# A change to a kernel

A Trainium2 kernel in raw Bass. Each change is traced through the code before it is run; then its result is given, and at the end why.

## The inputs

From the reference program:

~~~python
D_MODEL = 1024
BATCH = 1
SEQ = 256
DEPTH = 2
CHUNK = 64
BRANCH_W = 512
N_BRANCH = 3
EPS = 1e-6
SG_BLOCK = 128
SG_GROUPS = 4
SG_GROUP_W = BRANCH_W // SG_GROUPS
MLA_HEADS = 8
MLA_NOPE = 64
MLA_ROPE = 32
MLA_QK = MLA_NOPE + MLA_ROPE
MLA_V = 64
MLA_Q_RANK = 256
MLA_KV_RANK = 128
ROPE_THETA = 10000.0
Q_BLOCK = 128
GLA_HEADS = 4
GLA_DK = 64
GLA_DV = 128
GLA_GATE_RANK = 16
GLA_TAU = 16.0
SPLITS = (BRANCH_W, BRANCH_W, BRANCH_W,
          MLA_Q_RANK, MLA_KV_RANK, MLA_ROPE, MLA_HEADS * MLA_V,
          GLA_HEADS * GLA_DK, GLA_HEADS * GLA_DK, GLA_HEADS * GLA_DV,
          GLA_GATE_RANK, GLA_HEADS * GLA_DV,
          N_BRANCH * D_MODEL)
IN_COLS = sum(SPLITS)
DEPTH_2 = 1
HEAD_DIM = 64
GRID_W = 64
N_MEM = 256
NA_HEADS = 6
NA_WIN_ROWS = 8
NA_WIN_COLS = 16
ML_HEADS = 4
ML_CHUNK = 64
GDN_HEADS = 6
GDN_CHUNK = 64
CONV_K = 5
N_DIR = 2
XA_HEADS = 4
XA_HEAD_DIM = D_MODEL // XA_HEADS
D_FF = 4 * D_MODEL
NA_WIDTH = NA_HEADS * HEAD_DIM
def setup_inputs(seed=0):
    out = dict(first_inputs(seed))
    for name, value in second_inputs(seed + 1).items():
        if name != "x":
            out[name + "_2"] = value
    return out
def setup_inputs(seed=0):
    import zlib
    import numpy as np
    out = dict(_drawn_inputs(seed))
    spreads = {}
    factors = {'sg_ln_g': 8.0,
     'sg_ln_b': 8.0,
     'sg_b': 7.864,
     'mla_cq_g': 8.0,
     'mla_ckv_g': 8.0,
     'mla_q_g': 8.0,
     'mla_k_g': 8.0,
     'gla_o_g': 5.069,
     'norm_mix_w_2': 3.162,
     'na_rel_bias_2': 8.0,
     'ml_i_bias_2': 64.0,
     'ml_norm_w_2': 28.445,
     'gdn_norm_w_2': 8.0,
     'norm_xa_w_2': 8.0,
     'norm_mem_w_2': 8.0,
     'norm_ffn_w_2': 11.812,
     'norm_out_w_2': 8.13}
    for name, (base, spread) in spreads.items():
        noise = np.random.default_rng([zlib.crc32(name.encode()), seed]).standard_normal(out[name].shape)
        drawn = base * np.exp(spread * noise) if base else spread * noise
        out[name] = jnp.asarray(drawn.astype(out[name].dtype))
    for name, factor in factors.items():
        out[name] = (out[name] * factor).astype(out[name].dtype)
    return out
~~~

## The kernel

This version passes the check below. Parts that the changes do not touch are left out, as marked.

~~~python
from contextlib import ExitStack
import numpy as np
import concourse.bass as bass
from concourse import mybir
from concourse.alu_op_type import AluOpType as ALU
F32 = mybir.dt.float32
F32R = mybir.dt.float32r
I32 = mybir.dt.int32
I8 = mybir.dt.int8
ACT = mybir.ActivationFunctionType
X = mybir.AxisListType.X
P = 128
S = 256
T = S // P
D = 1024
KD = D // P
BANK = 512
# ... lines 18 to 24 left out
COL_CQ, COL_CKV, COL_KR, COL_ZB = 1536, 1792, 1920, 1952
COL_QC, COL_KC, COL_VC, COL_GC, COL_ZC, COL_GATE = 2464, 2720, 2976, 3488, 3504, 4016
MH, MQK, NOPE, ROPE = 8, 96, 64, 32
# ... lines 28 to 31 left out
SLOTS1 = [(COL_CQ, 416, 1), (COL_U, 512, 1), (COL_V, 512, 1), (COL_Z, 512, 1), (COL_ZB, 512, 1),
# ... lines 33 to 35 left out
BRANCH_SCALE = (0.5, 0.25, 0.5)
# ... lines 37 to 42 left out
NH, HD, GW = 6, 64, 64
MLH = 4
# ... lines 45 to 55 left out
CHUNKS = 4
# ... lines 57 to 62 left out
def bc(ap, pos, n):
    dims = [list(d) for d in ap.ap]
    dims.insert(pos, [0, n])
    return bass.AP(tensor=ap.tensor, offset=ap.offset, ap=dims)
def build(nc, A, out):
    ctx = ExitStack()
    with ctx:
        def sb(name, shape, dt=F32):
            return ctx.enter_context(nc.sbuf_tensor(name, shape, dt))
        sems = {}
        made = {}
        def ev(name):
            if name not in sems:
                sems[name] = ctx.enter_context(nc.semaphore(name))
            return sems[name]
# ... lines 78 to 87 left out
        hT = sb("hT", [P, 2, KD, S], F32R)
# ... lines 89 to 91 left out
        proj_all = sb("proj", [P, T * COL_GATE])
        arena = sb("arena", [P, ARENA_W])
        arena_r = nc.alloc_sbuf_tensor_at("arena_r", [P, ARENA_W], F32R, offset=nc.sbuf_base - 4 * ARENA_W)
        tiny = sb("tiny", [P, 544])
        ident = sb("ident", [P, P])
# ... lines 97 to 111 left out
        ssum = sb("ssum", [P, 16])
# ... lines 113 to 118 left out
        def at(where, off, *shape):
            n = int(np.prod(shape))
            ap = where[:, off:off + n]
            if len(shape) == 1:
                return ap
            names = "abcde"[:len(shape)]
            return ap.rearrange("p (%s) -> p %s" % (" ".join(names), " ".join(names)),
                                **dict(zip(names[1:], shape[1:])))
        proj = at(proj_all, 0, T, COL_GATE)
        gate = at(arena, 0, 3 * KD, S)
        RA, RB, RC, PB = 6144, 9216, 13312, 17408
        qk = at(arena, RA, T, 2 * MH, MQK)
        sc = at(arena, RA, 3, 1024)
# ... lines 132 to 137 stand in the diff
        sgwT = at(arena, PB + 512, 4, P)
        ln_g = at(arena, PB + 1024, 512)
        ln_b = at(arena, PB + 1536, 512)
        wuq = at(arena, PB + 2048, 2, MH * MQK)
        wukv = at(arena, PB + 3584, 1024)
        qk_g = at(arena, PB + 4608, 2, MQK)
        o_g = at(arena, PB + 4800, GDV)
        wgu = at(arena, PB + 4928, 256)
        rows = at(arena, PB + 5952, P)
# ... lines 147 to 157 left out
        flag = sb("flag", [P, 1])
# ... lines 159 to 254 left out
        def open_bank(pe, name, n=1):
            while turn[0] % 8 + n > 8 or held & set(range(turn[0] % 8, turn[0] % 8 + n)):
                turn[0] += 1
            b = turn[0] % 8
            turn[0] += n
            for lead, use in sorted({last[c] for c in range(b, b + n) if last[c]}):
                pe.wait_ge(bank_free[lead], use)
            uses[b] += 1
            for c in range(b, b + n):
                last[c] = (b, uses[b])
            assert name not in where, name
            where[name] = (b, uses[b])
            return bank_view(b, n)
        def bank_view(b, n):
            return psum[:, b, :] if n == 1 else psum[:, b:b + n, :].rearrange("p b n -> p (b n)")
        def filled(ins, name):
            ins.then_inc(bank_full[where[name][0]], 1)
        def full(eng, name, n=1):
            b, u = where[name]
            eng.wait_ge(bank_full[b], u)
            return bank_view(b, n)
        def copied(eng, *names):
            for b in sorted({where[n][0] for n in names}):
                eng.wait_ge(bank_free[b], max(where[n][1] for n in names if where[n][0] == b))
        def free(name):
            return bank_free[where[name][0]], where[name][1]
# ... lines 281 to 284 left out
        def w_cols(w, c0, n, more=False):
            rows_ = KD // CHUNKS
            for c in range(CHUNKS):
                src = w[c * rows_ * P:(c + 1) * rows_ * P, c0:c0 + n].rearrange("(k p) n -> p k n", p=P)
                if more:
                    i = len(chunks) - CHUNKS + c
                    parts, k, width = chunks[i]
                    chunks[i] = (parts + [(width, n, src)], k, width + n)
                else:
                    chunks.append(([(0, n, src)], rows_, n))
# ... lines 295 to 302 left out
        def plain(view):
            return view.bitcast(F32)
# ... lines 305 to 335 left out
        def _(pe):
            mm = nc.tensor.matmul
            turn_ = nc.tensor.transpose
# ... lines 339 to 377 left out
            def hold(names):
                banks = [open_bank(pe, n) for n in names]
                held.update(where[n][0] for n in names)
                return banks
            def let_go(names):
                held.difference_update(where[n][0] for n in names)
# ... lines 384 to 387 left out
            def cols_steps(tag, lhs, parts=1):
                names = [(*tag, t, q) for t in range(T) for q in range(parts)]
                banks = dict(zip(names, hold(names)))
                for c in range(CHUNKS):
# ... lines 392 to 405 left out
                    else:
                        slot_done((*tag, T - 1, parts - 1))
                        let_go(names)
                    yield c
            def gemm_cols(tag, lhs, parts=1, after={}):
                run(cols_steps(tag, lhs, parts), after)
# ... lines 412 to 436 left out
            def rows_T_steps(tag, rhs, n, ready, pair=2):
                names = [(*tag, g) for g in range(4)]
                banks = hold(names)
# ... lines 440 to 460 left out
                let_go(names)
# ... lines 462 to 464 left out
            def T_steps(tag, rhs, tiles=4):
                names = [(*tag, g) for g in range((tiles + 1) // 2)]
                banks = hold(names)
                for c in range(CHUNKS):
# ... lines 469 to 479 left out
                    else:
                        slot_done(names[-1])
                        let_go(names)
                    yield c
            def gemm_T(tag, rhs, tiles=4, after={}):
                run(T_steps(tag, rhs, tiles), after)
# ... lines 486 to 488 left out
            filled(turn_(b[:, 0:R_MIX], rows[0:R_MIX, :], ident[0:R_MIX, 0:R_MIX]), "norm_cols")
            pe.wait_ge(ev("x_in"), 16 * T)
            for g in range(4):
                b = open_bank(pe, ("x0", g))
                for k in range(2):
                    for t in range(T):
                        c = t * D + (2 * g + k) * P
                        m = turn_(b[:, k * S + t * P:k * S + (t + 1) * P], xn[:, c:c + P], ident[:, :])
                filled(m, ("x0", g))
            for l in range(DEPTH):
                def p1(i, after={}):
                    gemm_cols(("p1", l, i), hT, parts=SLOTS1[i][2], after=after)
                def gates(i):
                    gemm_T(("gate", l, i), hT)
                x_parts[:] = [KD * l, CHUNKS]
                p1(0)
                if l == 0:
                    pe.wait_ge(ev("rows_in"), 16 * N_ROWS_DMA)
                    b = open_bank(pe, "cols")
                    turn_(b[:, 0:R_END], rows[0:R_END, :], ident[0:R_END, 0:R_END])
                    filled(turn_(b[:, P:P + 48], gate_rows[0:48, :], ident[0:48, 0:48]), "cols")
# ... lines 510 to 512 left out
                for t in range(T):
                    b = open_bank(pe, ("cT", l, t))
                    for k in range(3):
                        m = turn_(b[:, k * P:(k + 1) * P], cn[:, t, k * P:(k + 1) * P], ident[:, :])
# ... lines 517 to 534 left out
                for t in range(T):
                    for g in range(4):
                        b = open_bank(pe, ("qkT", l, t, g))
                        for k in range(4):
                            m = turn_(b[0:MQK, k * P:(k + 1) * P], qk[:, t, 4 * g + k, :], ident[:, :])
# ... lines 540 to 542 left out
                for j, (t, h0, hn) in enumerate(SC):
                    n = P * (t + 1)
                    b = open_bank(pe, ("sc", l, j), 2)
                    for h in range(hn):
                        m = mm(b[:, h * n:(h + 1) * n], qkT[0:MQK, h0 + h, t * P:(t + 1) * P], qkT[0:MQK, MH + h0 + h, 0:n],
# ... lines 548 to 551 left out
                for t in range(T):
                    m = turn_(b[0:GRANK, t * P:(t + 1) * P], proj[:, t, COL_GC:COL_GC + GRANK], ident[:, :])
                filled(m, ("glrT", l))
                pe.wait_ge(ev("const_ready"), 2)
                gates(0)
# ... lines 557 to 559 left out
                    m = mm(b[:, t * 256:(t + 1) * 256], glrT[0:GRANK + 1, t * P:(t + 1) * P], wgu[0:GRANK + 1, :], start=True, stop=True)
                filled(m, ("gg", l))
                gates(1)
                for j in range(3):
                    pe.wait_ge(ev("p_ready"), 3 * l + j + 1)
                    for q in range(2):
                        b = open_bank(pe, ("pT", l, j, q))
                        for k in range(4):
                            m = turn_(b[:, k * P:(k + 1) * P], sc[:, j, (4 * q + k) * P:(4 * q + k + 1) * P], ident[:, :])
# ... lines 569 to 582 stand in the diff
                    for t in range(T):
                        m = mm(b[:, t * 256:(t + 1) * 256], mat, gl_la[:, t, :], start=True, stop=True)
                    filled(m, (name, l))
                b = open_bank(pe, ("gdec", l), 2)
                for n in range(1, 3):
                    r = CH * (n % 2)
                    for pr in range(2):
                        c = BANK * (n - 1) + pr
# ... lines 591 to 597 stand in the diff
                    for k in range(4):
                        m = turn_(b[:, k * P:(k + 1) * P], gl_qk[:, t, k * P:(k + 1) * P], ident[:, :])
                    filled(m, ("gqkT", l, t))
                b = open_bank(pe, ("sgT", l))
                for g in range(4):
                    m = turn_(b[:, g * P:(g + 1) * P], sgw[:, g, :], ident[:, :])
                filled(m, ("sgT", l))
                copied(pe, ("p1", l, 7, 0, 0), ("p1", l, 7, 1, 0))
                b = open_bank(pe, ("gu", l), 2)
                for n in range(3):
                    r = CH * (n % 2)
                    for h in range(GH):
                        o = 64 * (h % 2)
                        c = (n % 2) * BANK + (n // 2) * 256 + (h // 2) * P
                        m = mm(b[o:o + 64, c:c + P], gl_ks[r:r + CH, n // 2, h * 64:(h + 1) * 64],
                               proj[r:r + CH, n // 2, COL_VC + h * P:COL_VC + (h + 1) * P], start=True, stop=True)
# ... lines 614 to 623 left out
                gates(4)
                pe.wait_ge(ev("vn_ready"), l + 1)
                pe.wait_ge(ev("sgw_ready"), l + 1)
                for t in range(T):
                    b = open_bank(pe, ("sv", l, t))
                    for g in range(4):
                        m = mm(b[:, g * P:(g + 1) * P], sgwT[:, g, :], proj[:, t, COL_V + g * P:COL_V + (g + 1) * P],
# ... lines 631 to 634 left out
                for t in range(T):
                    b = open_bank(pe, ("go", l, t), 2)
                    for h in range(GH):
                        c = BANK * (h % 2) + (h // 2) * P
                        mm(b[:, c:c + P], gl_att[:, t, 2 * (h % 2) + h // 2, :], proj[:, t, COL_VC + h * P:COL_VC + (h + 1) * P],
                           start=(h < 2), stop=True, skip_group_check=True)
                    for pr in range(GH // 2):
                        for n in range(max(1, 2 * t), 2 * t + 2):
                            r = CH * (n % 2)
                            for z in range(2):
                                o, c = 64 * z, BANK * z + pr * P
                                m = mm(b[r:r + CH, c:c + P], gl_qkT[o:o + 64, pr, n * CH:(n + 1) * CH],
                                       gl_st[o:o + 64, n - 1, pr, :], start=False, stop=True, skip_group_check=True)
                    filled(m, ("go", l, t))
                def turn_branch(i):
                    if i == 1:
                        copied(pe, ("sv", l, 0), ("sv", l, 1))
                    else:
                        pe.wait_ge(ev(f"y{i}_ready"), l + 1)
                    c0 = (COL_ZB, COL_U, COL_ZC)[i]
                    for t in range(T):
                        b = open_bank(pe, ("yT", l, i, t))
                        for k in range(4):
                            m = turn_(b[:, k * P:(k + 1) * P], proj[:, t, c0 + k * P:c0 + (k + 1) * P], ident[:, :])
                        filled(m, ("yT", l, i, t))
# ... lines 660 to 666 stand in the diff
                turn_branch(2)
                branch(1)
                branch(2)
                gemm_rows_T(("wo", l), hT, KD, lambda k: pe.wait_ge(ev("mlo_ready"), 4 * l + k // 2 + 1))
            def turns(name, pieces, rows_=P):
                b = open_bank(pe, name)
                for k, piece in enumerate(pieces):
                    m = turn_(b[0:rows_, k * P:(k + 1) * P], piece, ident[:, :])
# ... lines 675 to 685 left out
            def p2(i, after={}):
                gemm_cols(("p2", i), hT, 2, after)
# ... lines 688 to 690 left out
            gemm_T(("cv", 0), hT, 3)
            gemm_T(("cv", 1), hT, 3, {0: squares_sum(2), 3: rms_row(2)})
            gemm_T(("cv", 2), hT, 3)
# ... lines 694 to 717 left out
            def memory_rows():
# ... lines 719 to 721 left out
                for q, src in enumerate((ml_g, ml_bl)):
                    for d in range(2):
                        for t in range(T):
                            c = ((q * 2 + d) * 2 + t) * P
                            m = turn_(b[0:MLH, c:c + P], src[:, t, d * 4:d * 4 + 4], ident[:, :])
# ... lines 727 to 773 left out
            def memory_maxima():
                pe.wait_ge(ev("mlm_ready"), 1)
                b = open_bank(pe, "mlcol")
                for q in range(3):
                    for t in range(T):
                        for d in range(2):
                            c = (q * 2 + t) * 8 + d * 4
                            m = turn_(b[:, c:c + 4], ml_max[0:MLH, q, d, t * P:(t + 1) * P], ident[0:MLH, 0:MLH])
# ... lines 782 to 991 left out
            mixed = rows_T_steps(("wo2",), y2T, KD, lambda k: pe.wait_ge(ev("lo_made"), SPLITS1 * DEPTH + 2 * (1 + k // 3 if k < 5 else 3)))
# ... lines 993 to 1022 left out
            pe.wait_ge(ev("lo_made"), SPLITS1 * DEPTH + 6 + XH)
# ... lines 1024 to 1035 left out
        def _(dve):
            V = nc.vector
            def v(ins, name="dve"):
                done(dve, ins, name)
# ... lines 1040 to 1048 left out
            def weights_lo(n):
                for _ in range(n):
# ... lines 1051 to 1053 left out
                    V.tensor_tensor(chunk_view(ring_lo, RAW, c), chunk_view(ring, RAW, c), plain(chunk_view(ring_hi, RING_HI, c)),
                                    ALU.subtract).then_inc(ev("wlo_ready"), 1)
# ... lines 1056 to 1090 left out
            hi_seen = [0]
            def low(name, b, dst_lo, dst_hi, scale):
                hi_seen[0] += 1
                dve.wait_ge(ev("hi_made"), hi_seen[0])
                ins = V.scalar_tensor_tensor(out=dst_lo, in0=b, scalar=scale, in1=plain(dst_hi), op0=ALU.mult, op1=ALU.subtract)
                ins.then_inc(*free(name)[:1], 1)
                dve.wait_ge(*free(name))
                v(V.memset(flag[:, :], 0.0), "lo_made")
# ... lines 1099 to 1112 left out
            for l in range(DEPTH):
# ... lines 1114 to 1132 left out
                def gates(i):
                    for g in range(2):
                        n = ("gate", l, i, g)
                        b = full(dve, n).rearrange("p (a b) -> p a b", a=2)
                        c = 4 * i + 2 * g
                        v(V.tensor_tensor(gate[:, c:c + 2, :], b, bc(rx_row[:, :], 1, 2), ALU.mult), free(n))
# ... lines 1139 to 1142 left out
                for t in range(T):
                    v(V.tensor_scalar(cn[:, t, 0:256], proj[:, t, COL_CQ:COL_CQ + 256], rout[:, t:t + 1], None, ALU.mult))
                for t in range(T):
                    ins = V.tensor_scalar(cn[:, t, 256:384], proj[:, t, COL_CKV:COL_CKV + 128], rout[:, 2 + t:3 + t], None,
# ... lines 1147 to 1158 left out
                for t in range(T):
                    v(V.tensor_copy(qk[:, t, MH:2 * MH, NOPE:MQK], bc(proj[:, t, COL_KR:COL_KR + ROPE], 1, MH)),
                      "kr_ready" if t else "dve")
                weights_lo(2)
                uv = proj[:, :, 0:1024]
                th = at(tmp, 0, T, 1024)
# ... lines 1165 to 1171 left out
                zz = proj[:, :, COL_Z:COL_Z + 512]
                tz = at(tmp, 2048, T, 512)
# ... lines 1174 to 1177 left out
                qk2 = at(arena, RA, 2 * T * MH, MQK)
                for t in range(T):
                    dve.wait_ge(ev("qsq_ready"), 2 * l + t + 1)
                    v(V.tensor_reduce(ssq[:, 16 * t:16 * t + 16], at(tmp, t * 16 * MQK, 16, MQK), X, ALU.add))
# ... lines 1182 to 1185 left out
                for t in range(T):
                    q2 = qk2[:, 2 * MH * t:2 * MH * (t + 1), :]
                    v(V.tensor_tensor(q2, q2, bc(rout[:, 2 * MH * t:2 * MH * (t + 1)], 2, MQK), ALU.mult))
                    weights_lo(1)
                for t in range(T):
                    for z in range(2):
                        dst = qk[:, t, z * MH:(z + 1) * MH, :]
                        v(V.tensor_tensor(dst, dst, bc(qk_g[:, z, :], 1, MH), ALU.mult))
# ... lines 1194 to 1196 left out
                n = 2 * MH * HALF
                for t in range(T):
                    x1, x2 = qk[:, t, :, NOPE:NOPE + HALF], qk[:, t, :, NOPE + HALF:MQK]
                    cos, sin = bc(trig[:, 0, t, :], 1, 2 * MH), bc(trig[:, 1, t, :], 1, 2 * MH)
                    r = [at(tmp, k * n, 2 * MH, HALF) for k in range(4)]
# ... lines 1202 to 1205 left out
                    v(V.tensor_tensor(x1, r[0], r[1], ALU.subtract))
# ... lines 1207 to 1209 left out
                for t in range(T):
                    v(V.bn_stats(stat[:, t, 0:6], proj[:, t, COL_V:COL_V + 512]))
# ... lines 1212 to 1214 left out
                for t in range(T):
                    vt = proj[:, t, COL_V:COL_V + 512]
                    v(V.tensor_scalar(vt, vt, stat[:, t, 6:7], rout[:, t:t + 1], ALU.subtract, ALU.mult))
                weights_lo(1)
                vb = proj[:, :, COL_V:COL_V + 512]
                v(V.tensor_tensor(vb, vb, bc(ln_g, 1, T), ALU.mult))
                v(V.tensor_tensor(vb, vb, bc(ln_b, 1, T), ALU.add), "vn_ready")
                ub = proj[:, :, 0:512]
# ... lines 1223 to 1225 left out
                for j, (t, h0, hn) in enumerate(SC):
# ... lines 1227 to 1231 left out
                    v(V.tensor_tensor(s3, s3, bc(smax[:, 0:hn], 2, n), ALU.subtract), "s_ready")
                    if j:
                        weights_lo(1)
                gates(0)
                weights_lo(1)
                for j, (t, h0, hn) in enumerate(SC):
# ... lines 1238 to 1240 left out
                    v(V.tensor_reduce(ssum[:, t * MH + h0:t * MH + h0 + hn], s3, X, ALU.add))
                v(V.reciprocal(ssum[:, :], ssum[:, :]))
                weights_lo(1)
                n = ("gg", l)
                dve.wait_ge(ev("gln_ready"), l + 1)
                b = full(dve, n).rearrange("p (t n) -> p t n", t=T)
                v(V.tensor_scalar(gl_la, b, 0.0, None, ALU.min), free(n))
                v(V.tensor_tensor(gl_la, gl_la, gl_b, ALU.subtract), "la_ready")
                weights_lo(2)
                gates(1)
                weights_lo(2)
# ... lines 1252 to 1267 stand in the diff
                    dve.wait_ge(ev("const_ready"), 2)
                qc, kc = proj[:, :, COL_QC:COL_QC + 256], proj[:, :, COL_KC:COL_KC + 256]
                dve.wait_ge(ev("ge_ready"), l + 1)
                v(V.scalar_tensor_tensor(out=gl_qk[:, :, 0:256], in0=gl_e, scalar=GDK ** -0.5, in1=qc, op0=ALU.mult,
                                         op1=ALU.mult))
                v(V.tensor_tensor(gl_qk[:, :, 256:512], gl_e2, kc, ALU.mult))
                b = full(dve, ("gbl", l)).rearrange("p (t n) -> p t n", t=T)
                v(V.tensor_tensor(gl_b, b, gl_b, ALU.subtract), free(("gbl", l)))
# ... lines 1276 to 1281 stand in the diff
                b = full(dve, ("gu", l), 2)
                v(V.tensor_copy(gl_st[:, 0, :, :], b[:, 0:256].rearrange("p (a n) -> p a n", a=2)))
                for n in range(1, 3):
                    for pr in range(2):
                        c = 2 * (n - 1) + pr
                        c0 = (n % 2) * BANK + (n // 2) * 256 + pr * P
                        ins = V.scalar_tensor_tensor(out=gl_st[:, n, pr, :], in0=gl_st[:, n - 1, pr, :], scalar=gdec[:, c:c + 1],
                                                     in1=b[:, c0:c0 + P], op0=ALU.mult, op1=ALU.add)
                        v(ins, free(("gu", l)) if (n, pr) == (2, 1) else "dve")
# ... lines 1291 to 1302 left out
                gates(4)
                weights_lo(2)
                for t in range(T):
                    n = ("sv", l, t)
                    b = full(dve, n)
                    for g in range(4):
                        u = proj[:, t, g * P:(g + 1) * P]
# ... lines 1310 to 1313 left out
                for t in range(T):
                    n = ("go", l, t)
                    b = full(dve, n, 2).rearrange("p (z n) -> p z n", z=2)
                    o4 = gl_o[:, t, :].rearrange("p (h z n) -> p z h n", h=2, z=2)
                    for z in range(2):
                        ins = V.tensor_copy(o4[:, z, :, :], b[:, z, 0:256].rearrange("p (h n) -> p h n", h=2))
                        v(ins, free(n) if z else "dve")
                def low_branch(i):
                    for t in range(T):
# ... lines 1323 to 1329 stand in the diff
                weights_lo(1)
                rsqrt(8)
                o3 = at(arena, RC, 8, P)
                v(V.tensor_tensor(o3, o3, bc(rout[:, 0:8], 2, P), ALU.mult))
                v(V.tensor_tensor(o3, o3, bc(o_g, 1, 8), ALU.mult))
                v(V.tensor_tensor(zc, zc, gl_o, ALU.mult), "y2_ready")
                weights_lo(1)
                low_branch(1)
                gates(5)
                weights_lo(4)
                def low_merged(q):
                    m = merged[:, 2 * q:2 * q + 2, :]
                    dve.wait_ge(ev("mhi_ready"), 4 * l + q + 1)
                    v(V.scalar_tensor_tensor(out=hT[:, 1, 2 * q:2 * q + 2, :], in0=m, scalar=0.5, in1=plain(hT[:, 0, 2 * q:2 * q + 2, :]),
                                             op0=ALU.mult, op1=ALU.subtract), "mlo_ready")
                for i in range(3):
                    g = BRANCHES[i]
                    for q in range(4):
                        n = ("br", l, i, q)
                        c = KD * g + 2 * q
                        gt = gate[:, c:c + 2, :].rearrange("p a b -> p (a b)")
# ... lines 1351 to 1360 left out
                    if i == 0:
                        low_branch(2)
# ... lines 1363 to 1395 left out
            def decay_logs():
# ... lines 1397 to 1400 left out
                v(V.scalar_tensor_tensor(out=sp[:, :, 0:8], in0=sp[:, :, 0:8], scalar=0.0, in1=spl[:, :, 0:8], op0=ALU.min,
                                         op1=ALU.subtract), "lfg_ready")
                v(V.tensor_scalar(beta, beta, 0.5, 0.5, ALU.mult, ALU.add))
            z2 = proj2[:, :, K_GDZ:K_GDZ + 384]
            def memory_scales():
# ... lines 1406 to 1408 left out
                for t in range(T):
                    v(V.tensor_scalar(mem_diag[:, t, :], ident[:, :], rout[:, t:t + 1], None, ALU.mult), "diag_ready" if t else "dve")
            def memory_low(g):
                b = full(dve, ("memT", g))
                dve.wait_ge(ev("memhi_ready"), 2 * g + 2)
                for k in range(2):
                    c = 2 * g + k
                    v(V.scalar_tensor_tensor(out=hT[:, 1, c, :], in0=b[:, k * S:(k + 1) * S], scalar=cols[:, R_MEM + c:R_MEM + c + 1],
                                             in1=plain(hT[:, 0, c, :]), op0=ALU.mult, op1=ALU.subtract), free(("memT", g)) if k else "dve")
# ... lines 1418 to 1431 left out
            def running_maxima():
                copied(dve, "mlrow")
                v(V.memset(ml_m[0:MLH, :, :], 0.0))
                for j in range(4):
                    for d in range(2):
                        n = j if d == 0 else 3 - j
                        src, dst = ml_row[0:MLH, 0, d, n * CH:(n + 1) * CH], ml_max[0:MLH, 0, d, n * CH:(n + 1) * CH]
                        if d:
                            src, dst = src[:, ::-1], dst[:, ::-1]
                        v(V.tensor_tensor_scan(dst, src, src, ml_m[0:MLH, d, j:j + 1], ALU.max, ALU.max))
                        e = n * CH + (0 if d else CH - 1)
                        v(V.tensor_tensor(ml_m[0:MLH, d, j + 1:j + 2], ml_max[0:MLH, 0, d, e:e + 1], ml_row[0:MLH, 1, d, e:e + 1], ALU.add))
                for q in range(2):
                    for d in range(2):
                        src = ml_m[0:MLH, d, q:q + 4]
                        if d:
                            src = src[:, ::-1]
                        dst = ml_max[0:MLH, 1 + q, d, :].rearrange("p (a b) -> p a b", a=4)
                        v(V.tensor_copy(dst, bc(src, 2, CH)), "mlm_ready" if (q, d) == (1, 1) else "dve")
            def decay_differences(t):
                for d in range(2):
# ... lines 1453 to 1455 left out
                    v(V.tensor_tensor(gd_att[:, t, d, :, :], b, bc(c, 2, CH), ALU.subtract), free(n))
# ... lines 1457 to 1486 left out
            def mlstm_decays():
                for t in range(T):
                    for d in range(2):
                        n = ("mrow", t, d)
                        b = full(dve, n)[:, 0:MLH * CH].rearrange("p (h n) -> p h n", h=MLH)
                        v(V.tensor_tensor(ml_p[:, t, d, :, :], bc(ml_g[:, t, d * 4:d * 4 + 4], 2, CH), b, ALU.subtract), free(n))
# ... lines 1493 to 1495 left out
                v(V.tensor_tensor(ml_e[:, 0, :, :], ml_col[:, 1, :, :], ml_col[:, 0, :, :], ALU.subtract))
                v(V.scalar_tensor_tensor(out=ml_e[:, 1, :, :], in0=ml_b, scalar=-1.0, in1=ml_col[:, 0, :, :], op0=ALU.mult,
                                         op1=ALU.subtract))
# ... lines 1499 to 1828 left out
            for i in range(16):
# ... lines 1830 to 1836 left out
                v(V.tensor_tensor(h1T[:, 1, 2 * i:2 * i + 2, :], h1[:, i % 4, :, :], plain(h1T[:, 0, 2 * i:2 * i + 2, :]),
                                  ALU.subtract), "h1_ready")
# ... lines 1839 to 1853 left out
        def _(act):
            AC = nc.scalar.activation
            def a(ins, name="act"):
                done(act, ins, name)
            def residual_hi(tag, g0, *gs, dst_r=hT):
                for g in gs:
                    copied(act, (*tag, g))
                    for k in (2 * g, 2 * g + 1):
                        a(AC(dst_r[:, 0, k, :], xT[:, k, :], ACT.Copy, scale=cols[:, g0 + k:g0 + k + 1]), "xhi_ready")
# ... lines 1863 to 1866 left out
            def weights_hi(n=CHUNKS):
                for _ in range(n):
                    c = hi_next[0]
                    hi_next[0] += 1
                    act.wait_ge(ev(f"raw_full{c % RAW}"), landed(c))
                    if c >= RING_HI:
                        act.wait_ge(*release[c - RING_HI])
                    AC(chunk_view(ring_hi, RING_HI, c), chunk_view(ring, RAW, c), ACT.Copy).then_inc(ev("whi_ready"), 1)
            def memory_high(g):
                b = full(act, ("memT", g))
                for k in range(2):
                    c = 2 * g + k
                    a(AC(hT[:, 0, c, :], b[:, k * S:(k + 1) * S], ACT.Copy, scale=cols[:, R_MEM + c:R_MEM + c + 1]), "memhi_ready")
            def high(name, dst, shape, scale=1.0):
                b = full(act, name).rearrange("p (a b) -> p a b", a=shape)
                a(AC(dst, b, ACT.Copy, scale=scale), "hi_made")
            def copy_out(name, dst, n, shape=None, scale=1.0, func=ACT.Copy, rows_=P, banks=1):
                b = full(act, name, banks)[0:rows_, 0:n]
                if shape:
                    b = b.rearrange("p (a b) -> p a b", a=shape)
                a(AC(dst, b, func, scale=scale), free(name))
            act.dma_start(rows[R_NORM:R_MIX, :], A["norm_g"].rearrange("l (k p) -> (l k) p", p=P)).then_inc(ev("norm_in"), 16)
            for l in range(DEPTH):
                def p1(i):
                    c0, n, parts = SLOTS1[i]
                    n //= parts
                    for t in range(T):
                        for q in range(parts):
                            copy_out(("p1", l, i, t, q), proj[:, t, c0 + q * n:c0 + (q + 1) * n], n, scale=rx[:, t:t + 1])
                def gates(i):
                    for g in range(2):
                        copied(act, ("gate", l, i, g))
                        for c in (4 * i + 2 * g, 4 * i + 2 * g + 1):
                            o = 3 * KD * l + c
                            a(AC(gate[:, c, :], gate[:, c, :], ACT.Tanh, scale=0.5, bias=gate_b[:, o:o + 1]), "gate_ready")
                if l:
                    weights_hi(2)
                    residual_hi(("wo", l - 1), R_NORM + KD * l, 0, 1, 2, 3)
                    weights_hi(2)
                else:
                    residual_hi(("x0",), R_NORM, 0, 1)
                    weights_hi(1)
                    residual_hi(("x0",), R_NORM, 2)
                    weights_hi(1)
                    residual_hi(("x0",), R_NORM, 3)
                    weights_hi(2)
                squares()
                weights_hi(6)
                act.wait_ge(ev("rx_ready"), l + 1)
                p1(0)
                for t in range(T):
                    a(AC(tmp[:, 0:256], proj[:, t, COL_CQ:COL_CQ + 256], ACT.Square, accum_out=ssq[:, 4 + t:5 + t]))
                for t in range(T):
                    a(AC(tmp[:, 0:128], proj[:, t, COL_CKV:COL_CKV + 128], ACT.Square, accum_out=ssq[:, 6 + t:7 + t]),
# ... lines 1921 to 1925 left out
                weights_hi(1)
                p1(1)
                weights_hi(4)
                p1(2)
                a(AC(at(tmp, 0, T, 1024), proj[:, :, 0:1024], ACT.Square), "uvsq_ready")
                weights_hi(2)
                act.wait_ge(ev("uvarg_ready"), l + 1)
                a(AC(tmp[:, 0:2048], tmp[:, 0:2048], ACT.Tanh, scale=GELU_C), "uvtanh_ready")
                weights_hi(1)
                p1(3)
                a(AC(at(tmp, 2048, T, 512), proj[:, :, COL_Z:COL_Z + 512], ACT.Tanh, scale=0.5), "ztanh_ready")
                weights_hi(2)
                for t in range(T):
                    for h in range(2):
                        copy_out(("uq", l, t, h), qk[:, t, 4 * h:4 * h + 4, :], 384, shape=4)
                        n = ("ukv", l, t, h)
                        b = full(act, n).rearrange("p (h n) -> p h n", h=4)
                        a(AC(qk[:, t, MH + 4 * h:MH + 4 * h + 4, 0:NOPE], b[:, :, 0:NOPE], ACT.Copy))
                        a(AC(mv[:, t, h * 256:(h + 1) * 256].rearrange("p (h n) -> p h n", h=4), b[:, :, NOPE:2 * NOPE], ACT.Copy),
# ... lines 1945 to 1948 left out
                    a(AC(at(tmp, t * 16 * MQK, 16, MQK), qk[:, t, :, :], ACT.Square), "qsq_ready")
                    weights_hi(1)
                weights_hi(1)
                p1(4)
                weights_hi(4)
                p1(5)
                weights_hi(4)
                p1(6)
                weights_hi(1)
                for t in range(T):
                    a(AC(glrT[0:32, t * P:(t + 1) * P], ones[0:32, :], ACT.Copy))
                for t in range(T):
                    for g in range(4):
                        copy_out(("qkT", l, t, g), qkT[0:MQK, 4 * g:4 * g + 4, t * P:(t + 1) * P], BANK, shape=4, rows_=MQK)
                weights_hi(3)
                p1(7)
                for j in range(3):
                    copy_out(("sc", l, j), sc[:, j, :], 1024, scale=MQK ** -0.5, banks=2)
                weights_hi(1)
                copy_out(("glrT", l), glrT[0:GRANK, :], S, rows_=GRANK)
                weights_hi(1)
                for j in range(3):
                    act.wait_ge(ev("s_ready"), 3 * l + j + 1)
                    a(AC(sc[:, j, :], sc[:, j, :], ACT.Exp), "p_ready")
                    if j:
                        weights_hi(1)
                gates(0)
                weights_hi(1)
# ... lines 1977 to 1979 left out
                a(AC(flat, flat, ACT.Exp, scale=-1.0))
                a(AC(flat, flat, ACT.Ln, bias=1.0), "gln_ready")
                weights_hi(3)
                gates(1)
                for j in range(3):
                    for q in range(2):
                        copy_out(("pT", l, j, q), pT[:, j, 4 * q:4 * q + 4, :], BANK, shape=4)
                weights_hi(4)
                gates(2)
                a(AC(at(tmp, 1024, T, 512), proj[:, :, COL_ZB:COL_ZB + 512], ACT.Tanh, scale=0.5))
                a(AC(at(tmp, 2048, T, 512), proj[:, :, COL_ZC:COL_ZC + 512], ACT.Tanh, scale=0.5), "zb_ready")
                weights_hi(1)
                copy_out(("gb", l), flat, BANK)
                a(AC(gl_e, gl_b, ACT.Exp, scale=1.0 / GTAU))
                a(AC(gl_e2, gl_b, ACT.Exp, scale=-1.0 / GTAU), "ge_ready")
                b = full(act, ("gdec", l), 2).rearrange("p (z n) -> p z n", z=2)[:, :, 0:2]
# ... lines 1996 to 2002 stand in the diff
                gates(3)
                weights_hi(4)
                gates(4)
                def branch_hi(i):
# ... lines 2007 to 2013 stand in the diff
                weights_hi(4)
                full(act, ("br", l, 0, 3))
                branch_hi(2)
                weights_hi(4)
                weights_hi(3)
                for q in range(4):
                    act.wait_ge(ev("merged_ready"), 4 * l + q + 1)
                    a(AC(hT[:, 0, 2 * q:2 * q + 2, :], merged[:, 2 * q:2 * q + 2, :], ACT.Copy, scale=0.5), "mhi_ready")
                weights_hi(2)
                weights_hi(4)
            def p2(i):
                for t in range(T):
                    for q in range(2):
                        c = SLOTS2T[i] + q * 260
                        copy_out(("p2", i, t, q), proj2[:, t, c:c + 260], 260, scale=rx[:, t:t + 1])
            def conv_centre(p):
                copied(act, ("cv", p // 2, p % 2))
                for j in range(3 * (p // 2) + 2 * (p % 2), 3 * (p // 2) + 2 + p % 2):
                    c = R_CONV + 18 + j
                    a(AC(conv[:, j, :], gd_th[:, j, :], ACT.Copy, scale=cols[:, c:c + 1]), "tap_ready")
            def conv_tanh(q):
                act.wait_ge(ev("conv_done"), 3 * q + 3)
                a(AC(gd_th[:, 3 * q:3 * q + 3, :], conv[:, 3 * q:3 * q + 3, :], ACT.Tanh, scale=0.5), "convtanh_ready")
            mix = DEPTH * LAYER_CHUNKS
            def hi_until(c):
                weights_hi(mix + c - hi_next[0])
# ... lines 2040 to 2066 left out
            a(AC(at(arena, PC, 640), at(arena, PC, 640), ACT.Copy, scale=0.5), "w_ready")
            p2(0)
            hi_until(20)
            a(AC(beta, proj2[:, :, K_GDB:K_GDB + 12], ACT.Tanh, scale=0.5))
            hi_until(21)
            a(AC(zt, proj2[:, :, K_GDZ:K_GDZ + 384], ACT.Tanh, scale=0.5), "zt_ready")
# ... lines 2073 to 2077 left out
            a(AC(spl, spl, ACT.Exp, scale=-1.0))
            a(AC(spl, spl, ACT.Ln, bias=1.0), "spln_ready")
            copy_out(("gT", 0, 0), gd[:, 0, 0:384], 384)
            copy_out(("gT", 1, 0), gd[:, 1, 0:384], 384)
            p2(1)
            copy_out(("gT", 0, 1), gd[:, 0, 384:768], 384)
            copy_out(("gT", 1, 1), gd[:, 1, 384:768], 384)
# ... lines 2085 to 2088 left out
            copy_out("cum", cum, 80)
            hi_until(26)
            copy_out(("gT", 0, 2), gd[:, 0, 768:1152], 384)
            copy_out(("gT", 1, 2), gd[:, 1, 768:1152], 384)
            a(AC(ot, proj2[:, :, C_MLO:C_MLO + 256], ACT.Tanh, scale=0.5), "ot_ready")
# ... lines 2094 to 2098 left out
            def turned_keys(t):
                for q in range(2):
                    copy_out(("gqT", t, q), gd_T[:, 3 * q:3 * q + 3, t * P:(t + 1) * P], 384, shape=3)
            def turned_scaled_keys(t):
                for d in range(2):
                    copy_out(("gkT", t, d), gd_kbT[:, t, d, :, :], 384, shape=3)
# ... lines 2105 to 2108 left out
            def turned_memory_heads(t):
                n = ("mlT", t)
                b = full(act, n).rearrange("p (k n) -> p k n", k=4)
                a(AC(ml_T[:, 0:2, t * P:(t + 1) * P], b[:, 0:2, :], ACT.Copy))
                a(AC(ml_T[:, 2:4, t * P:(t + 1) * P], b[:, 2:4, :], ACT.Copy, scale=HD ** -0.5), free(n))
# ... lines 2114 to 2126 left out
            copy_out("mlrow", ml_row[0:MLH, :, :, :].rearrange("p q d n -> p (q d n)"), 1024, rows_=MLH, banks=2)
# ... lines 2128 to 2133 left out
            def inverse_start(t):
                for d in range(2):
                    copy_out(("inv0", t, d), gd_inv[0][:, t, d, :, :], 384, shape=6)
            def inverse_level(k, t):
                for d in range(2):
                    copy_out(("tx", k, t, d), gd_x[:, t, d, :, :], 384, shape=6)
            def turned_window_heads(t):
                copy_out(("naT", t, 0), na_T[:, 0:3, t * P:(t + 1) * P], 384, shape=3, scale=HD ** -0.5)
                copy_out(("naT", t, 1), na_T[:, 3:6, t * P:(t + 1) * P], 384, shape=3)
            def window_exp(t, z):
# ... lines 2144 to 2149 left out
                AC(rtmp[:, 31:32], na_sum[:, 0:1], ACT.Copy).then_inc(free(("nas", t, z))[0], 1)
            def delta_factors(t):
                for d in range(2):
                    copy_out(("gu2", t, d), gd_u[:, t, d, :, :], 384, shape=6)
                for d in range(2):
                    n = ("gw", t, d)
                    b = full(act, n, 2).rearrange("p (r n) -> p r n", r=2)[:, :, 0:3 * CH].rearrange("p r (q n) -> p r q n", q=3)
                    a(AC(gd_wk[:, t, d, :, :].rearrange("p q (r n) -> p r q n", r=2), b, ACT.Copy), free(n))
            def turned_weights(t):
                for q in range(3):
                    i = 12 * t + 4 * q
                    copy_out(("napT", t, q), na_pT[:, i:i + 4, :], BANK, shape=4)
            def memory_k(i):
                for g in range(2):
                    copy_out(("xk", i, g), xk_T[:, i, g * BANK:(g + 1) * BANK], BANK)
            def memory_v(i):
                for t in range(T):
                    copy_out(("xv", i, t, 0), x_v[:, t, i * BANK:(i + 1) * BANK], BANK)
            def high_mixed(name, k0, k1):
                for t in range(T):
                    n = ("yT2", name, t)
                    b = full(act, n)[:, 0:(k1 - k0) * P].rearrange("p (a b) -> p a b", a=k1 - k0)
                    a(AC(y2T[:, 0, k0:k1, t * P:(t + 1) * P], b, ACT.Copy), "hi_made")
# ... lines 2173 to 2176 left out
            copy_out("mlcol", ml_col[:, :, :, :].rearrange("p q t n -> p (q t n)"), 48)
# ... lines 2178 to 2277 left out
        def _(pool):
# ... lines 2279 to 2316 left out
            def layer_vectors(l):
                if l:
                    pool.wait_ge(ev("y2_ready"), l)
                for dst, src in ((sgw, A["sg_w"][l].rearrange("g i j -> i g j")),
# ... lines 2321 to 2329 left out
                    pool.dma_start(dst, src).then_inc(ev("layer_in"), 16)
            def second_vectors():
                pool.wait_ge(ev("y2_ready"), DEPTH)
                for dst, src in ((ml_w, across(A["ml_norm_w_2"][0], 256)), (gd_w, across(A["gdn_norm_w_2"][0], 384)),
                                 (if_b[:, 0:8], across(A["ml_i_bias_2"][0], 8)), (if_b[:, 8:16], across(A["ml_f_bias_2"][0], 8)),
                                 (dt_b, across(A["gdn_dt_bias_2"][0], 12)), (a_log, across(A["gdn_a_log_2"][0], 12))):
                    pool.dma_start(dst, src).then_inc(ev("second_in"), 16)
            def relative_bias(t):
                bias = A["na_rel_bias_2"]
                rows_n, cols_n = bias.shape[2], bias.shape[3]
                for rl in range(2):
                    for h in range(NH):
                        off = h * rows_n * cols_n + (7 - 2 * t - rl) * cols_n + 15 - 63
                        src = bass.AP(tensor=bias.tensor, offset=bias.offset + off, ap=[[1, 64], [cols_n, 4], [1, GW]])
                        dst = na_raw[64 * rl:64 * rl + 64, t, h, :].rearrange("p (a b) -> p a b", a=4)
                        pool.dma_start(dst, src).then_inc(ev("second_in"), 16)
# ... lines 2346 to 2383 left out
        def _(sp_):
            for t in range(T):
                sp_.dma_start(xn[:, t * D:(t + 1) * D], A["x"][0, t * P:(t + 1) * P, :]).then_inc(ev("x_in"), 16)
            for c, (parts, _, _) in enumerate(chunks):
                if c == RAW:
                    for r0, row_src in ((R_MIX, A["norm_mix_w_2"].rearrange("l (k p) -> (l k) p", p=P)),
# ... lines 2390 to 2396 left out
                        sp_.dma_start(rows[r0:r0 + row_src.shape[0], :], row_src).then_inc(ev("rows_in"), 16)
# ... lines 2398 to 2402 left out
                for w0, w, src in parts:
                    sp_.dma_start(chunk_view(ring, RAW, c)[:, :, w0:w0 + w], src).then_inc(ev(f"raw_full{c % RAW}"), 16)
# ... lines 2405 to 2428 left out
~~~

## The check

Each version is built for the chip and then run in the instruction-level simulator with its race detector on. The run must end, and the outputs must be finite and agree with the reference within bounds. A version can fail by a data race, a semaphore race, a deadlock, NaN or inf, wrong values, a read of memory that it has not written, or a refusal by the build. The simulator fills memory that was never written with NaN and refuses most reads of bytes that still belong to an earlier tile.

## Change 1, to the kernel above

~~~diff
--- before.py
+++ after.py
@@ -132,6 +132,7 @@
         qkT = at(arena, RB, 2 * MH, S)
         pT = at(arena, RB, 3, MH, P)
         tmp = at(arena, RC, 3072)
+        y0T = at(tmp, 0, 4, S)
         mv = at(arena, RC + 3072, T, MH * NOPE)
         yT = at(arena_r, RB, 2, 2, 4, S)
         sgw = at(arena, PB, 4, P)
@@ -569,14 +570,25 @@
                         filled(m, ("pT", l, j, q))
                 gates(2)
                 copied(pe, *[("pT", l, j, q) for j in range(3) for q in range(2)])
-                for t in range(T):
-                    b = open_bank(pe, ("pv", l, t))
-                    for h in range(MH):
+                pv = hold([("pv", l, t) for t in range(T)])
+                for t in range(T):
+                    b = pv[t]
+                    for pr in range(MH // 2):
                         for k in range(t + 1):
-                            src = pT[:, 0, h, :] if t == 0 else pT[:, 1 + h // 4, 2 * (h % 4) + k, :]
-                            m = mm(b[:, h * NOPE:(h + 1) * NOPE], src, mv[:, k, h * NOPE:(h + 1) * NOPE],
-                                   start=(k == 0), stop=(k == t))
+                            for z in range(2):
+                                h = 2 * pr + z
+                                src = pT[:, 0, h, :] if t == 0 else pT[:, 1 + h // 4, 2 * (h % 4) + k, :]
+                                m = mm(b[64 * z:64 * z + 64, pr * P:(pr + 1) * P], mv[:, k, h * NOPE:(h + 1) * NOPE], src,
+                                       start=(k == 0), stop=(k == t))
                     filled(m, ("pv", l, t))
+                def attention_gate_turns():
+                    pe.wait_ge(ev("y0_ready"), l + 1)
+                    for t in range(T):
+                        b = open_bank(pe, ("zT", l, t))
+                        for k in range(4):
+                            m = turn_(b[:, k * P:(k + 1) * P], proj[:, t, COL_ZB + k * P:COL_ZB + (k + 1) * P], ident[:, :])
+                        filled(m, ("zT", l, t))
+                    let_go([("pv", l, t) for t in range(T)])
                 pe.wait_ge(ev("la_ready"), l + 1)
                 for name, mat in (("gb", causal[:, 0, :]), ("gbl", blk[:, :])):
                     b = open_bank(pe, (name, l))
@@ -591,7 +603,7 @@
                         m = mm(b[:, c:c + 1], gl_la[r:r + CH, n // 2, pr * P:(pr + 1) * P], ones[r:r + CH, 0:1],
                                start=True, stop=True)
                 filled(m, ("gdec", l))
-                gates(3)
+                gemm_T(("gate", l, 3), hT, after={1: attention_gate_turns})
                 pe.wait_ge(ev("gqk_ready"), l + 1)
                 for t in range(T):
                     b = open_bank(pe, ("gqkT", l, t))
@@ -660,7 +672,6 @@
                 def branch(i):
                     pe.wait_ge(ev("lo_made"), SPLITS1 * l + 2 * (i + 1))
                     gemm_rows_T(("br", l, i), yT[:, 1 - i % 2, :, :, :], 4, lambda k: None, 1 + i // 2)
-                turn_branch(0)
                 gates(5)
                 turn_branch(1)
                 branch(0)
@@ -1252,16 +1263,13 @@
                 weights_lo(2)
                 gates(2)
                 weights_lo(2)
-                for t in range(T):
-                    n = ("pv", l, t)
-                    b = full(dve, n).rearrange("p (h n) -> p h n", h=MH)
-                    v(V.tensor_tensor(at(tmp, t * 512, MH, NOPE), b, bc(ssum[:, t * MH:(t + 1) * MH], 2, NOPE), ALU.mult), free(n))
                 zb = proj[:, :, COL_ZB:COL_ZB + 512]
                 zc = proj[:, :, COL_ZC:COL_ZC + 512]
                 dve.wait_ge(ev("zb_ready"), l + 1)
                 tb = at(tmp, 1024, T, 512)
                 v(V.scalar_tensor_tensor(out=zb, in0=tb, scalar=1.0, in1=zb, op0=ALU.add, op1=ALU.mult))
-                v(V.tensor_tensor(zb, zb, at(tmp, 0, T, 512), ALU.mult), "y0_ready")
+                z4 = zb.rearrange("p t (h n) -> p t h n", h=MH)
+                v(V.tensor_tensor(z4, z4, bc(ssum[:, :].rearrange("p (t h) -> p t h", t=T), 3, NOPE), ALU.mult), "y0_ready")
                 tc = at(tmp, 2048, T, 512)
                 v(V.scalar_tensor_tensor(out=zc, in0=tc, scalar=1.0, in1=zc, op0=ALU.add, op1=ALU.mult))
                 if l == 0:
@@ -1276,6 +1284,13 @@
                 dve.wait_ge(ev("gks_ready"), l + 1)
                 v(V.tensor_tensor(gl_ks, gl_b, kc, ALU.mult), "gqk_ready")
                 weights_lo(2)
+                for t in range(T):
+                    n = ("pv", l, t)
+                    copied(dve, ("zT", l, t))
+                    y = y0T[:, :, t * P:(t + 1) * P]
+                    v(V.tensor_tensor(y, full(dve, n).rearrange("p (k n) -> p k n", k=4), y, ALU.mult), "y0T_ready")
+                    dve.wait_ge(ev("y0T_ready"), T * l + t + 1)
+                    v(V.memset(flag[:, :], 0.0), free(n))
                 gates(3)
                 weights_lo(1)
                 copied(dve, ("gdec", l))
@@ -1323,7 +1338,11 @@
                         n = ("yT", l, i, t)
                         b = full(dve, n).rearrange("p (k n) -> p k n", k=4)
                         low(n, b, yT[:, 1 - i % 2, 1, :, t * P:(t + 1) * P], yT[:, 1 - i % 2, 0, :, t * P:(t + 1) * P], BRANCH_SCALE[i])
-                low_branch(0)
+                for t in range(T):
+                    hi_seen[0] += 1
+                    dve.wait_ge(ev("hi_made"), hi_seen[0])
+                    v(V.scalar_tensor_tensor(out=yT[:, 1, 1, :, t * P:(t + 1) * P], in0=y0T[:, :, t * P:(t + 1) * P], scalar=BRANCH_SCALE[0],
+                                             in1=plain(yT[:, 1, 0, :, t * P:(t + 1) * P]), op0=ALU.mult, op1=ALU.subtract), "lo_made")
                 v(V.tensor_tensor(gl_sq, gl_o, gl_o, ALU.mult))
                 v(V.tensor_reduce(ssq[:, 0:8], at(arena, RC + 1024, 8, P), X, ALU.add))
                 v(V.tensor_scalar(rin[:, 0:8], ssq[:, 0:8], 1.0 / GDV, EPS, ALU.mult, ALU.add))
@@ -1996,7 +2015,10 @@
                 a(AC(gdec[:, :].rearrange("p (z n) -> p z n", z=2), b, ACT.Exp, scale=1.0 / GTAU), free(("gdec", l)))
                 copied(act, ("gbl", l))
                 a(AC(gl_b, gl_b, ACT.Exp, scale=1.0 / GTAU), "gks_ready")
-                weights_hi(3)
+                weights_hi(1)
+                for t in range(T):
+                    copy_out(("zT", l, t), y0T[:, :, t * P:(t + 1) * P], BANK, shape=4)
+                weights_hi(2)
                 for t in range(T):
                     copy_out(("gqkT", l, t), gl_qkT[:, :, t * P:(t + 1) * P], BANK, shape=4)
                 copy_out(("sgT", l), sgwT[:, :, :], BANK, shape=4)
@@ -2007,7 +2029,9 @@
                     for t in range(T):
                         high(("yT", l, i, t), yT[:, 1 - i % 2, 0, :, t * P:(t + 1) * P], 4, BRANCH_SCALE[i])
                 weights_hi(1)
-                branch_hi(0)
+                for t in range(T):
+                    act.wait_ge(ev("y0T_ready"), T * l + t + 1)
+                    a(AC(yT[:, 1, 0, :, t * P:(t + 1) * P], y0T[:, :, t * P:(t + 1) * P], ACT.Copy, scale=BRANCH_SCALE[0]), "hi_made")
                 weights_hi(3)
                 branch_hi(1)
                 gates(5)
~~~

### Trace

1. Hunks in order.
 - Names: `y0T = at(tmp, 0, 4, S)`, columns 0 to 1023 of `tmp`.
 - PE pv: two held banks, now producing [64, 128] blocks with `mv` stationary and `pT` moving; new `attention_gate_turns` opens `("zT", l, t)` and lets pv go.
 - PE gate 3: `gemm_T(..., after={1: attention_gate_turns})`.
 - PE: `turn_branch(0)` removed.
 - DVE: early pv multiply removed; `ssum` folded into `zb`.
 - DVE: new block multiplies pv by `y0T`, semaphore `y0T_ready`, then frees pv by a memset of `flag`.
 - DVE: `low_branch(0)` replaced by two reads of `y0T` into `yT[:, 1, 1]`.
 - ACT: `weights_hi(3)` split as 1 and 2 around two `zT` copies into `y0T`.
 - ACT: `branch_hi(0)` replaced by two copies of `y0T` into `yT[:, 1, 0]`.

2. Does the pv layout match? The output at `b[64*z:64*z+64, pr*P:(pr+1)*P]` is `mv.T @ pT`: value rows by 128 queries. For h = 5, pr = 2 and z = 1, so feature 5*64+d = 320+d lies in chunk 2, partition 64+d. That equals the transposed layout of `zb` in `zT` (chunk k, partition p is feature 128k+p). Dividing by the softmax sum is per token and head; `z4` times the broadcast of `ssum` does that before the transpose. The algebra holds.

3. Do the accumulation groups spoil one another? For t = 1, pr = 0 the order is k0z0 (start), k0z1 (start), k1z0, k1z1. The z = 0 block covers quadrants 0 and 1, z = 1 quadrants 2 and 3. The Trainium skill's page on PSUM says a first matmul clears bits over the bank times the quadrants written, and groups in different quadrants are independent. At pr = 1 the new start clears bits of pr = 0, which is already complete, and leaves its data. This closes.

4. Can the held banks or the hook deadlock? PE order is pv, gb, gbl, gdec (two banks), gate 3 (two held), then zT inside gate 3. The six banks not under pv include gate 3's two, so zT lands on banks last used by gb, gbl, gdec or older users. Those are freed by ACT's `copy_out(("gb", l), ...)`, DVE's `free(("gbl", l))` and ACT's gdec Exp, all ahead of ACT's zT copy and DVE's `copied(dve, ("zT", l, t))`. `pe.wait_ge(ev("y0_ready"), l + 1)` is met by DVE before any wait on zT.

5. Could the weight ring close a cycle? ACT does one `weights_hi`, then waits for zT, which needs gate 3's first chunks, `y0_ready` and those frees. DVE's `weights_lo(2)` lies after gbl's free, and zT needs gate 3's first two chunks, 44 and 45 of the layer (counted from 0), while ACT has made 49 high parts before its zT copies and DVE 48 low parts before that `weights_lo(2)`, so a chunk that zT needs never waits for the second `weights_hi(2)`. Gate 3's later chunks need `y0_ready` and bank frees only. Ring sizes are left out, but no printed wait points back to zT from what zT needs.

6. pv release: DVE multiplies with increment to `y0T_ready`, waits `T * l + t + 1` (1, 2, then 3, 4), and the memset increments `free(n)`. Two increments a layer match. One PSUM input and one SBUF input in the multiply are legal, and `y` as input and output is the same range. `hi_made` and `lo_made` still get two increments for branch 0, ahead of branch 1, so `SPLITS1 * l + 2 * (i + 1)` remains right.

7. Who else uses `tmp` columns 0 to 1023 while `y0T` lives? Earlier use: the rope temporaries `r` by DVE, before `y0_ready`; ACT's first write of `y0T` follows the zT transposes, which follow `y0_ready`. That side is ordered. ACT's tanh results lie at 1024 and 2048, outside.

8. Later use: `tmp = at(arena, RC, 3072)`, so `y0T` is arena columns RC to RC + 1023. After the replaced `low_branch(0)` stands `o3 = at(arena, RC, 8, P)`, also RC to RC + 1023. It is multiplied by `rout` and by `o_g`, and the next line is `V.tensor_tensor(zc, zc, gl_o, ALU.mult)`. The definition of `gl_o` is left out, but the normalised values pass from `o3` to `gl_o` with no copy between, and `gl_sq` (the square of `gl_o`) is reduced at RC + 1024, right behind it. So `gl_o` is this range: T × 512 = 1024 columns, the very bytes of `y0T`.

9. When is `gl_o` written? DVE's go loop: `ins = V.tensor_copy(o4[:, z, :, :], b[:, z, 0:256]...)` with `o4 = gl_o[:, t, :]...`. It runs after `gates(4)`, `weights_lo(2)` and the sv loop, and before the new reads of `y0T` in the replaced `low_branch(0)`. In the old code the pv product in `tmp` was already consumed into `zb` by then; now `y0T` must live past it.

10. Does anything hold the go loop until ACT has read `y0T`? ACT's reads are `a(AC(yT[:, 1, 0, ...], y0T[...], ACT.Copy, ...), "hi_made")`, after ACT's `gates(4)` and `weights_hi(1)`. ACT's `gates(4)` begins with `copied(act, ("gate", l, 4, g))`, which waits for DVE's `gates(4)`. From there DVE goes to sv and go with waits on `full(dve, ("sv", ...))` and `full(dve, n, 2)`, both from PE. PE's printed lines from gates(4) to go wait for `vn_ready` and `sgw_ready`, not for an ACT action after gates(4). DVE's wait on `hi_made` comes only after the go loop. So ACT's read and DVE's write of RC to RC + 1023 are unordered: a write after read across two engines. The page on architecture says the engines run in parallel and synchronise only by semaphores.

11. Even if ACT reads in time, DVE's own low part then reads `y0T` after the go loop has replaced it by `gl_o`: `BRANCH_SCALE[0] * gl_o - hi` is no longer a small correction, so branch 0 would be wrong on every schedule. That is a value fault, seen only at the output comparison.

12. A second place: ACT now writes `yT[:, 1, 0]`, arena columns from RB + 2048, without having waited for any PE work after go, where the old path came through `turn_branch(0)` on PE. Whether the go operands lie there is in left-out lines, so nothing rests on it.

13. Weighing: the layout, accumulation, bank and semaphore counts hold. The lifetime of `y0T` does not: `gl_o` takes its bytes before either reader is sure to be done. The pair of ACT read and DVE write has no ordering on any printed wait, and a race detector meets it in layer 0, before the wrong low part can reach an output. The forecast is a data race, with wrong values behind it.

Verdict before the run: it fails with a data race (chance of passing: 4 in 100).

### Result

The version failed with a data race.

~~~text
RaceCondition: Single-core race (core 0)
WRITE(arena) without proper synchronization with prior op READ(arena) which is Activation instruction #169, but this WRITE is only synchronized with Activation instructions through #168.
Prior Instruction I-12149 : ACT Activation wait:S[y0T_ready]>=1 out=[dt.float32r@arena_r_50_set+11264:[[23488, 128], [256, 4], [1, 128]]] in=[dt.float32@arena_set+13312:[[23488, 128], [256, 4], [1, 128]], 0, 0.5, 0] func=ActivationFunctionType.Copy  update:S[hi_made]++1
Current Instruction I-9304 : DVE TensorCopy wait:S[bank_full2]>=12 out=[dt.float32@arena_set+13312:[[23488, 128], [256, 2], [1, 128]]] in=[dt.float32@psum_set+1024:[[4096, 128], [1, 256]]]  update:S[dve]++1
~~~

## Trying a fix

Steps 8 to 10: the prior READ by ACT (`hi_made`) and the current DVE WRITE share arena+13312, which is RC, `y0T` under `gl_o`. `y0T` needs bytes free until branch 0 is split. The `zb` columns of `proj` are dead after `zT`. Step 12's `yT` write waits for go.

~~~diff
--- before.py
+++ after.py
@@ -133,5 +133,5 @@
         pT = at(arena, RB, 3, MH, P)
         tmp = at(arena, RC, 3072)
-        y0T = at(tmp, 0, 4, S)
+        y0T = proj[:, :, COL_ZB:COL_ZB + 512].rearrange("p t (k n) -> p t k n", k=4)
         mv = at(arena, RC + 3072, T, MH * NOPE)
         yT = at(arena_r, RB, 2, 2, 4, S)
@@ -1288,5 +1288,5 @@
                     n = ("pv", l, t)
                     copied(dve, ("zT", l, t))
-                    y = y0T[:, :, t * P:(t + 1) * P]
+                    y = y0T[:, t, :, :]
                     v(V.tensor_tensor(y, full(dve, n).rearrange("p (k n) -> p k n", k=4), y, ALU.mult), "y0T_ready")
                     dve.wait_ge(ev("y0T_ready"), T * l + t + 1)
@@ -1342,5 +1342,5 @@
                     hi_seen[0] += 1
                     dve.wait_ge(ev("hi_made"), hi_seen[0])
-                    v(V.scalar_tensor_tensor(out=yT[:, 1, 1, :, t * P:(t + 1) * P], in0=y0T[:, :, t * P:(t + 1) * P], scalar=BRANCH_SCALE[0],
+                    v(V.scalar_tensor_tensor(out=yT[:, 1, 1, :, t * P:(t + 1) * P], in0=y0T[:, t, :, :], scalar=BRANCH_SCALE[0],
                                              in1=plain(yT[:, 1, 0, :, t * P:(t + 1) * P]), op0=ALU.mult, op1=ALU.subtract), "lo_made")
                 v(V.tensor_tensor(gl_sq, gl_o, gl_o, ALU.mult))
@@ -2018,5 +2018,5 @@
                 weights_hi(1)
                 for t in range(T):
-                    copy_out(("zT", l, t), y0T[:, :, t * P:(t + 1) * P], BANK, shape=4)
+                    copy_out(("zT", l, t), y0T[:, t, :, :], BANK, shape=4)
                 weights_hi(2)
                 for t in range(T):
@@ -2030,7 +2030,8 @@
                         high(("yT", l, i, t), yT[:, 1 - i % 2, 0, :, t * P:(t + 1) * P], 4, BRANCH_SCALE[i])
                 weights_hi(1)
+                full(act, ("go", l, T - 1), 2)
                 for t in range(T):
                     act.wait_ge(ev("y0T_ready"), T * l + t + 1)
-                    a(AC(yT[:, 1, 0, :, t * P:(t + 1) * P], y0T[:, :, t * P:(t + 1) * P], ACT.Copy, scale=BRANCH_SCALE[0]), "hi_made")
+                    a(AC(yT[:, 1, 0, :, t * P:(t + 1) * P], y0T[:, t, :, :], ACT.Copy, scale=BRANCH_SCALE[0]), "hi_made")
                 weights_hi(3)
                 branch_hi(1)
~~~

Each `zT` bank is full only after PE has read that `t` of `zb`, so ACT may overwrite it; the next layer's `p1(4)` follows `branch(0)` and its wait on `lo_made`. The columns cost no space. The go wait stands where ACT formerly waited for the later `turn_branch(0)`, so a new deadlock is unlikely. Layer 1's held banks, the weight ring and the never-compared values remain the risk. Chance of passing: 85 in 100.

The patched version passed the check.

The pass bears out the move of `y0T` as a cure, though the patched version was not run on a chip. ACT's wait for `("go", l, T - 1)` is added order that may be more than needed: it guards against an overlap resting on left-out lines, no run tested it alone, and it gives up splitting branch 0's high part on ACT while PE does go. That `zb` is dead after `zT` holds on the printed lines only.

## Why change 1 failed

The rule comes from the code: bytes lent to a kept value must not be rewritten before its last reader on either engine. Before the change the pv product in `tmp` was consumed into `zb` ahead of the go loop, and `branch_hi(0)` read PSUM. A chip would be harmed (not run): by the Trainium skill's architecture page the engines run in parallel, and DVE's low part reads `gl_o` on any schedule.

The trace in hindsight. Steps 8 to 10 decided it, and they hold. Step 8 inferred the place of `gl_o` because its definition is left out; the message settled it. Step 10 rested on printed PE waits and did not examine `weights_lo(2)`; the message's count of #168 against #169 shows that no wait covers the read.

Step 5 says that gate 3's later chunks need only `y0_ready` and bank frees. They also need their weights, which ACT prepares in `weights_hi` and DVE in `weights_lo`; the failure did not turn on this.

Step 11's second fault, the low part built from `gl_o`, is gone from the patched version too, since `y0T` now lies in `proj`. Step 12's doubt about `yT[:, 1, 0]` rested on left-out lines. The failing run raised no objection there before it stopped, and the patched version adds a wait at that place, so its pass does not show whether the doubt was founded.

To carry over. When a change keeps a value in shared scratch past the point where it was formerly consumed, list every other view of those columns up to the new last reader on each engine, and find the wait that orders each overwrite after it.
